# A change to a kernel

A Trainium2 kernel in Tile for eight cores. Each change is traced through the code before it is run; then its result is given, and at the end why.

## The inputs

From the reference program:

~~~python
D_MODEL = 1024
BATCH = 1
SEQ = 1024
DEPTH = 1
ATT_HEADS = 8
ATT_KV_HEADS = 2
ATT_HEAD_DIM = 64
ATT_WIDTH = ATT_HEADS * ATT_HEAD_DIM
WINDOW = 128
ATT_BLOCK = 128
N_BUCKETS = 32
MAX_DISTANCE = 128
ML_HEADS = 4
ML_DQK = 64
ML_DV = 128
ML_WIDTH = ML_HEADS * ML_DV
ML_CHUNK = 64
CONV_K = 4
D_MIX = ATT_WIDTH + ML_WIDTH
IN_SPLITS = [ATT_WIDTH, ATT_KV_HEADS * ATT_HEAD_DIM, ATT_KV_HEADS * ATT_HEAD_DIM,
             ML_HEADS * ML_DQK, ML_HEADS * ML_DQK, ML_WIDTH, ML_WIDTH, ML_HEADS, ML_HEADS]
N_IN = sum(IN_SPLITS)
SPLIT_POINTS = [int(v) for v in np.cumsum(IN_SPLITS)[:-1]]
N_GROUPS = 4
EXPERTS_PER_GROUP = 4
N_EXPERTS = N_GROUPS * EXPERTS_PER_GROUP
TOP_K = 2
D_FF_EXPERT = 512
EPS = 1e-6
kernel_name = "hymba_swa_mlstm_hier_moe"
_drawn_inputs = setup_float32
def setup_float32(seed: int = 0) -> dict:
    key = jax.random.key(0)
    ks = jax.random.split(key, 20)
    f32 = jnp.float32
    nrm = lambda k, shape, s: jax.random.normal(k, shape, f32) * s
    gate_b = jnp.concatenate([
        nrm(ks[9], (DEPTH, ML_HEADS), 0.1),
        jnp.linspace(3.0, 6.0, ML_HEADS, dtype=f32)[None, :] + nrm(ks[10], (DEPTH, ML_HEADS), 0.1)], axis=-1)
    return {
        "x": nrm(ks[0], (BATCH, SEQ, D_MODEL), 1.0),
        "rel_bias": nrm(ks[1], (N_BUCKETS, ATT_HEADS), 0.5),
        "norm_mix_g": 1.0 + nrm(ks[2], (DEPTH, D_MODEL), 0.02),
        "w_in": nrm(ks[3], (DEPTH, D_MODEL, N_IN), D_MODEL ** -0.5),
        "q_norm_g": 1.0 + nrm(ks[4], (DEPTH, ATT_HEAD_DIM), 0.02),
        "k_norm_g": 1.0 + nrm(ks[5], (DEPTH, ATT_HEAD_DIM), 0.02),
        "attn_sink": nrm(ks[6], (DEPTH, ATT_HEADS), 0.5),
        "conv_w": nrm(ks[7], (DEPTH, CONV_K, 2 * ML_HEADS * ML_DQK), CONV_K ** -0.5),
        "conv_b": nrm(ks[8], (DEPTH, 2 * ML_HEADS * ML_DQK), 0.02),
        "gate_b": gate_b,
        "mlstm_norm_g": 1.0 + nrm(ks[11], (DEPTH, ML_WIDTH), 0.02),
        "w_out": nrm(ks[12], (DEPTH, D_MIX, D_MODEL), D_MIX ** -0.5),
        "norm_ffn_g": 1.0 + nrm(ks[13], (DEPTH, D_MODEL), 0.02),
        "w_router_group": nrm(ks[14], (DEPTH, D_MODEL, N_GROUPS), D_MODEL ** -0.5),
        "b_router_group": nrm(ks[15], (DEPTH, N_GROUPS), 0.01),
        "w_router_expert": nrm(ks[16], (DEPTH, D_MODEL, N_EXPERTS), D_MODEL ** -0.5),
        "b_router_expert": nrm(ks[17], (DEPTH, N_EXPERTS), 0.01),
        "w_gate": nrm(ks[18], (DEPTH, N_EXPERTS, D_MODEL, D_FF_EXPERT), D_MODEL ** -0.5),
        "w_up": nrm(jax.random.fold_in(ks[18], 1), (DEPTH, N_EXPERTS, D_MODEL, D_FF_EXPERT), D_MODEL ** -0.5),
        "w_down": nrm(ks[19], (DEPTH, N_EXPERTS, D_FF_EXPERT, D_MODEL), D_FF_EXPERT ** -0.5),
    }
def setup_float32(seed=0):
    import zlib
    import numpy as np
    out = dict(_drawn_inputs(seed))
    spreads = {}
    factors = {'q_norm_g': 6.43,
     'k_norm_g': 6.996,
     'attn_sink': 64.0,
     'conv_b': 2.866,
     'mlstm_norm_g': 10.103,
     'b_router_group': 62.3,
     'b_router_expert': 14.593,
     'norm_ffn_g': 3.235}
    for name, (base, spread) in spreads.items():
        noise = np.random.default_rng([zlib.crc32(name.encode()), seed]).standard_normal(out[name].shape)
        drawn = base * np.exp(spread * noise) if base else spread * noise
        out[name] = __import__('jax').numpy.asarray(drawn.astype(out[name].dtype))
    for name, factor in factors.items():
        out[name] = (out[name] * factor).astype(out[name].dtype)
    return out
def setup_inputs():
    return {k: jnp.asarray(v).astype(jnp.bfloat16) for k, v in setup_float32(0).items()}
~~~

## The kernel

This version passes the check below. Parts that the changes do not touch are left out, as marked.

~~~python
import math
from contextlib import ExitStack
import ml_dtypes
import numpy as np
import concourse.bass as bass
from concourse import mybir
from concourse.replica_groups import get_cc_xor_peer_info
ACT = mybir.ActivationFunctionType
ALU = mybir.AluOpType
AX = mybir.AxisListType
BF = mybir.dt.bfloat16
F32 = mybir.dt.float32
I32 = mybir.dt.int32
U32 = mybir.dt.uint32
GROUPS = [list(range(8))]
NEG = -1.0e30
EPS = 1e-6
CAP = 256
def input_shard_spec():
    return {}
def _consts():
    p = np.arange(128)
    big = np.concatenate([np.eye(128), np.eye(128)[::-1], (p[:, None] < p[None, :]).astype(np.float64)], 1)
    small = np.zeros((4, 768), np.float32)
    for h in range(4):
        small[h, h * 128:h * 128 + 128] = -1.0
    for i in range(2):
        small[2 * i, 512 + i * 128:512 + i * 128 + 64] = 1.0
        small[2 * i + 1, 512 + i * 128 + 64:512 + i * 128 + 128] = 1.0
    return big.astype(ml_dtypes.bfloat16), small
def _bucket_onehot():
# ... lines 32 to 34 left out
    for i in range(384):
        d = int(dist[i])
        if 0 <= d < 128:
            if d < 16:
                b = d
            else:
                b = 16 + int(np.float32(np.log(np.float32(d) / np.float32(16)) / math.log(8.0)) * np.float32(16))
                b = min(b, 31)
            oh[b, i] = 1.0
    msk = np.where((dist >= 0) & (dist < 128), 0.0, NEG).astype(np.float32)
    return oh, np.broadcast_to(msk[None], (8, 384)).astype(np.float32)
def kernel(tc, ins, outs):
    nc = tc.nc
    out = outs[0]
    V, A, P, S, T = nc.vector, nc.scalar, nc.gpsimd, nc.sync, nc.tensor
# ... lines 50 to 55 left out
    for c in range(8):
        pc[c, :, :8] = (np.arange(8) < c).astype(np.float32)[None]
        pc[c, :, 8] = 1.0 if c > 0 else 0.0
        pc[c, :, 9] = 0.0 if c > 0 else NEG
    pctab = nc.inline_tensor(pc, name="pctab")
    gr_d = nc.dram_tensor("gr_d", [8, 384], BF)
    t_all = nc.dram_tensor("t_all", [1024, 1024], BF)
    zb = [nc.dram_tensor(f"zb{i}", [1024, 512], BF) for i in range(2)]
# ... lines 64 to 68 left out
    ):
        stk = ExitStack()
        sp = stk.enter_context(tc.sbuf_pool(name="ph1", bufs=1))
# ... lines 72 to 74 left out
            def __init__(self, eng):
                self.eng = eng
            def __getattr__(self, name):
                f = getattr(self.eng, name)
                if not hold[0] or not callable(f):
                    return f
                def g(*a, **k):
                    i_ = f(*a, **k)
                    if isinstance(i_, bass.BassInstruction):
                        tc.keep_in_program_order(i_)
                    return i_
                return g
        V, A, P, T = (Kept(e) for e in (nc.vector, nc.scalar, nc.gpsimd, nc.tensor))
        S = Kept(nc.sync)
        W = wp.tile([128, 8, 2312], BF, name="W")
        win = ins["w_in"][0].rearrange("(k p) n -> p k n", p=128)
        def ldw(a, b):
            return S.dma_start(out=W[:, :, a:b], in_=win[:, :, a:b])
        def after(i_, j_, sync=False):
            tc.add_manual_dep(i_.ins, j_.ins.name, mybir.DependencyInfo(mybir.DependencyClass.Sync if sync else mybir.DependencyClass.NoSync, mybir.DependencyReason.DATA), reason="order")
        hold[0] = True
        xr = gp.tile([128, 2, 1024], BF, name="xr")
        S.dma_start(out=xr[:, 1, :], in_=ins["x"][0, bass.ds(pid * 128, 128), :])
# ... lines 98 to 100 left out
        pcs = cp.tile([128, 12], F32, name="pcs")
        S.dma_start(out=pcs[:], in_=pctab[bass.ds(pid, 1), :, :].rearrange("o p f -> (o p) f"))
        ldw(1280, 1792)
        prm = cp.tile([8, 128], BF, name="prm")
        A.dma_start(out=prm[:], in_=ins["norm_mix_g"][0, :].rearrange("(k p) -> k p", p=128))
        cst = cp.tile([128, 384], BF, name="cst")
        A.dma_start(out=cst[:], in_=ctab[:, :])
        rb = cp.tile([32, 8], BF, name="rb")
        A.dma_start(out=rb[:], in_=ins["rel_bias"][:, :])
        ohs = cp.tile([32, 768], BF, name="ohs")
        A.dma_start(out=ohs[:], in_=ohtab[:, :])
        prc = cp.tile([22, 128], BF, name="prc")
        P.dma_start(out=prc[0:16, :], in_=ins["conv_w"][0].rearrange("j (m p) -> (j m) p", p=128))
        P.dma_start(out=prc[16:20, :], in_=ins["conv_b"][0, :].rearrange("(m p) -> m p", p=128))
        gbr = cp.tile([128, 8], BF, name="gbr")
# ... lines 116 to 118 left out
        mh = cp.tile([128, 12], F32, name="mh")
        gs0 = cp.tile([128, 1], F32, name="gs0")
        V.memset(mh[:], -0.5)
        A.activation(gs0[:], mh[:, 0:1], ACT.Exp)
        zero = cp.tile([128, 128], BF, name="zero")
        V.memset(zero[:], 0.0)
        ones = cp.tile([128, 128], F32, name="ones")
        V.memset(ones[:], 1.0)
        onb = cp.tile([128, 128], BF, name="onb")
        V.memset(onb[:], 1.0)
        e064 = cp.tile([128, 256], F32, name="e064")
# ... lines 130 to 132 left out
        sml = cp.tile([128, 768], F32, name="sml")
        V.memset(sml[:], 0.0)
        zt = cp.tile([128, 1024], BF, name="zt")
        V.memset(zt[:], 0.0)
        gt = sp.tile([128, 128], F32, name="gt")
        V.memset(gt[:], 0.0)
        S.dma_start(out=sml[0:4, :], in_=stab[:, :])
        vm = sp.tile([128, 4, 129], F32, name="vm")
        V.memset(vm[:, :, 128:129], 1.0)
        ux = sp.tile([128, 2, 132], F32, name="ux")
        V.memset(ux[:, :, 131:132], 0.0)
        mskT = cp.tile([128, 128], BF, name="mskT")
        P.affine_select(out=mskT[:], in_=zero[:], pattern=[[1, 128]], compare_op=ALU.is_ge, fill=NEG, base=0, channel_multiplier=-1)
        idb = cst[:, 0:128]
        flip = cst[:, 128:256]
        psn = [0]
        def ps(shape, dt=F32, tag="a", bufs=2):
            psn[0] += 1
            return pb.tile(shape, dt, name=f"ps{psn[0]}", tag=tag, bufs=bufs)
        def rsqrt_a(dst, src, scale):
            V.tensor_scalar(dst, src, scale, EPS, op0=ALU.mult, op1=ALU.add)
        def rsqrt_b(dst):
            P.tensor_tensor(dst, dst, mh[:, 0:dst.shape[1]], op=ALU.pow)
        def rsqrt(dst, src, scale):
            rsqrt_a(dst, src, scale)
            rsqrt_b(dst)
        def busy(n):
            pw = ps([128, 384], tag="s", bufs=4)
            for _ in range(n):
                T.matmul(pw[:], lhsT=idb, rhs=cst[:], start=True, stop=True)
        pp_ = ps([128, 8], BF, tag="a")
        T.transpose(pp_[:], prm[:], idb[0:8, 0:8])
        ngx = cp.tile([128, 8], F32, name="ngx")
        V.tensor_copy(ngx[:], pp_[:])
        ssx = sp.tile([128, 2], F32, name="ssx")
        rx = sp.tile([128, 2], F32, name="rx")
        junk = gp.tile([128, 1024], BF, name="junk")
        hi = sp.tile([128, 8, 256], BF, name="hi")
        lo = sp.tile([128, 8, 256], BF, name="lo")
        idft = cp.tile([128, 128], F32, name="idft")
        idf = idft[:]
        tri = cp.tile([128, 128], F32, name="tri")
        px = {}
        for b in (1, 0):
            for kk in range(2):
                px[b, kk] = ps([128, 4, 128], BF, tag="s", bufs=4)
                for k in range(4):
                    T.transpose(px[b, kk][:, k, :], xr[:, b, (kk * 4 + k) * 128:(kk * 4 + k + 1) * 128], idb)
        xg = {}
        def x_g(b, kk):
            xg[b, kk] = sp.tile([128, 4, 128], F32, name="xg", bufs=2)
            V.tensor_tensor(xg[b, kk][:], px[b, kk][:], ngx[:, kk * 4:kk * 4 + 4].unsqueeze(2).to_broadcast([128, 4, 128]), op=ALU.mult)
            A.activation(hi[:, kk * 4:kk * 4 + 4, b * 128:b * 128 + 128], xg[b, kk][:], ACT.Copy)
        def x_lo(b, kk):
            d_ = (slice(None), slice(kk * 4, kk * 4 + 4), slice(b * 128, b * 128 + 128))
            V.tensor_tensor(lo[d_], xg[b, kk][:], hi[d_], op=ALU.subtract)
# ... lines 189 to 199 left out
        grp = ps([8, 384], tag="a")
        T.matmul(grp[:], lhsT=rb[:], rhs=ohs[:, 0:384], start=True, stop=True)
        grs = cp.tile([8, 384], BF, name="grs")
        V.tensor_tensor(grs[:], grp[:], ohs[0:8, 384:768], op=ALU.add)
# ... lines 204 to 207 left out
        bias = cp.tile([128, 8, 256], BF, name="bias")
        S.dma_start(out=bias[:], in_=bass.AP(tensor=gr_d, offset=0, ap=[[1, 128], [384, 8], [1, 256]]))
        busy(4)
        def projT(pst, c0, m, toks):
            n = 0
            for k in range(8):
                for h in (hi, lo):
                    T.matmul(pst, lhsT=W[:, k, c0:c0 + m], rhs=h[:, k, toks], start=(n == 0), stop=(n == 15))
                    n += 1
        def projR(pst, c0, w, b, ks=range(8)):
            for k in ks:
                for h in (hi, lo):
                    T.matmul(pst, lhsT=h[:, k, b * 128:b * 128 + 128], rhs=W[:, k, c0:c0 + w], start=(k == 0 and h is hi), stop=(k == 7 and h is lo))
        pg = ps([128, 8], tag="b")
        projR(pg[:], 2304, 8, 1)
        busy(4)
        V.tensor_copy(idft[:], idb)
        gp8 = sp.tile([128, 8], F32, name="gp8")
        V.scalar_tensor_tensor(gp8[:], pg[:], rx[:, 1:2], gbr[:], op0=ALU.mult, op1=ALU.add)
        af = sp.tile([128, 4], F32, name="af")
        V.scalar_tensor_tensor(af[:], gp8[:, 4:8], -1.0, gp8[:, 4:8], op0=ALU.mult, op1=ALU.max)
        A.activation(af[:], af[:], ACT.Exp, scale=-1.0)
        A.activation(af[:], af[:], ACT.Ln, bias=1.0)
        A.activation(gs0[:], af[:, 0:1], ACT.Tanh)
        rsqrt(rx[:, 0:1], ssx[:, 0:1], 1.0 / 1024)
        V.tensor_tensor(tri[:], idb, cst[:, 256:384], op=ALU.add)
        pp2 = ps([128, 22], BF, tag="a")
        T.transpose(pp2[:], prc[:], idb[0:22, 0:22])
        par = cp.tile([128, 22], F32, name="par")
        V.tensor_copy(par[:], pp2[:])
        gg = cp.tile([128, 1], F32, name="gg")
        V.scalar_tensor_tensor(gg[:], par[:, 20:21], 0.125, par[:, 21:22], op0=ALU.mult, op1=ALU.mult)
        dg = sp.tile([128, 131], F32, name="dg")
        V.tensor_scalar(dg[:, 3:131], idf, rx[:, 1:2], None, op0=ALU.mult)
        V.tensor_scalar(dg[:, 0:3], idf[:, 125:128], rx[:, 0:1], pcs[:, 8:9], op0=ALU.mult, op1=ALU.mult)
        nlf = sp.tile([128, 4], F32, name="nlf")
        V.scalar_tensor_tensor(nlf[:], gp8[:, 4:8], 0.0, af[:], op0=ALU.min, op1=ALU.subtract)
        V.tensor_scalar(nlf[:], nlf[:], -1.0, None, op0=ALU.mult)
        qk = sp.tile([128, 4, 131], F32, name="qk")
        cv = sp.tile([128, 4, 128], F32, name="cv")
        en = sp.tile([128, 4, 128], F32, name="en")
        qkT = sp.tile([128, 4, 128], F32, name="qkT")
        halo = slice(125, 256)
        def conv_a(mm):
            pq = ps([128, 2, 131], tag="b")
            for m2 in range(2):
                projT(pq[:, m2, :], 768 + (mm * 2 + m2) * 128, 128, halo)
            return pq
        def conv_b(mm, pq, act):
            sl = slice(mm * 2, mm * 2 + 2)
            V.tensor_tensor(qk[:, sl, :], pq[:], rbc[:].unsqueeze(1).to_broadcast([128, 2, 131]), op=ALU.mult)
            for m in (mm * 2, mm * 2 + 1):
                if act:
                    A.activation(cv[:, m, :], qk[:, m, 0:128], ACT.Identity, scale=par[:, m:m + 1], bias=par[:, 16 + m:17 + m])
                else:
                    V.tensor_scalar(cv[:, m, :], qk[:, m, 0:128], par[:, m:m + 1], par[:, 16 + m:17 + m], op0=ALU.mult, op1=ALU.add)
        def conv_c(mm, js):
            for j in js:
                for m in (mm * 2, mm * 2 + 1):
                    wj = par[:, j * 4 + m:1 + j * 4 + m]
                    V.scalar_tensor_tensor(cv[:, m, :], qk[:, m, j:j + 128], wj, cv[:, m, :], op0=ALU.mult, op1=ALU.add)
        def conv_d(mm):
            sl = slice(mm * 2, mm * 2 + 2)
            A.activation(en[:, sl, :], cv[:, sl, :], ACT.Tanh, scale=0.5)
            V.scalar_tensor_tensor(qkT[:, sl, :], en[:, sl, :], 1.0, cv[:, sl, :], op0=ALU.add, op1=ALU.mult)
        pqk = conv_a(1)
        prb = ps([128, 131], tag="a")
        T.matmul(prb[:], lhsT=ones[:], rhs=dg[:], start=True, stop=True)
        rbc = sp.tile([128, 131], F32, name="rbc")
        V.tensor_copy(rbc[:], prb[:])
        pv = ps([128, 512], tag="b")
        projR(pv[:], 1280, 512, 1, range(0, 4))
        pnf = ps([128, 4], tag="a")
        T.matmul(pnf[:], lhsT=tri[:], rhs=nlf[:], start=True, stop=True)
        pat_ = ps([4, 132], tag="a")
        T.matmul(pat_[:, 0:128], lhsT=gp8[:, 0:4], rhs=idf, start=True, stop=False)
        T.matmul(pat_[:, 0:128], lhsT=nlf[:], rhs=tri[:], start=False, stop=True)
        T.matmul(pat_[:, 128:129], lhsT=nlf[:], rhs=ones[:, 0:1], start=True, stop=True)
        projR(pv[:], 1280, 512, 1, range(4, 8))
        apT = sp.tile([4, 132], F32, name="apT")
        nF = sp.tile([128, 4], F32, name="nF")
        ap_ = sp.tile([128, 4], F32, name="ap_")
        agr = sp.tile([4, 2], F32, name="agr")
        mloc = sp.tile([128, 4], F32, name="mloc")
        wsx = sp.tile([128, 4], F32, name="wsx")
# ... lines 293 to 297 left out
        A.activation(en[:, 2:4, :], cv[:, 2:4, :], ACT.Tanh, scale=0.5)
        V.tensor_tensor_scan(gt[0:4, :], ones[0:4, :], apT[:, 0:128], NEG, op0=ALU.mult, op1=ALU.max)
        V.tensor_copy(nF[:], pnf[:])
        V.scalar_tensor_tensor(qkT[:, 2:4, :], en[:, 2:4, :], 1.0, cv[:, 2:4, :], op0=ALU.add, op1=ALU.mult)
# ... lines 302 to 306 left out
        qkr = sp.tile([128, 12, 64], F32, name="qkr")
        vhi = sp.tile([128, 2, 128], BF, name="vhi")
        vlo = sp.tile([128, 2, 128], BF, name="vlo")
        def kv_out(b, pkv):
            A.activation(qkr[:, 8 + 2 * b:10 + 2 * b, :], pkv[:, 0:128].rearrange("p (h d) -> p h d", h=2), ACT.Copy, scale=rx[:, b:b + 1])
            A.activation(vhi[:, b, :], pkv[:, 128:256], ACT.Copy, scale=rx[:, b:b + 1])
            V.scalar_tensor_tensor(vlo[:, b, :], pkv[:, 128:256], rx[:, b:b + 1], vhi[:, b, :], op0=ALU.mult, op1=ALU.subtract)
        pgt = ps([128, 64], tag="a")
        T.matmul(pgt[:], lhsT=gt[:], rhs=idf[:, 0:64], start=True, stop=True)
        pk = ps([128, 2, 128], tag="a")
        for i in range(2):
# ... lines 318 to 322 left out
        kw = sp.tile([128, 4, 64], F32, name="kw")
# ... lines 324 to 326 left out
        for i in range(2):
            for h2 in range(2):
                h = 2 * i + h2
                T.matmul(pu[h2 * 64:h2 * 64 + 64, i, 0:129], lhsT=kw[:, h, :], rhs=vm[:, h, :], start=True, stop=True)
        pa = ps([128, 2, 2], tag="a")
        for i in range(2):
            T.matmul(pa[:, i, :], lhsT=sml[0:4, 512 + i * 128:640 + i * 128], rhs=agr[:], start=True, stop=True)
        u_i = A.activation(ux[:, :, 0:129], pu[:, :, 0:129], ACT.Copy)
        V.tensor_copy(ux[:, :, 129:131], pa[:])
        projR(pkv1[:], 512, 256, 1, range(4, 8))
        uall = sp.tile([128, 8, 264], F32, name="uall")
        with tc.collective(replica_groups=GROUPS, shared_outs=[uall[:]], sems=1) as cc:
            (rs,) = cc.sems
            inc = cc.remote_dma_broadcast_einops(uall[:], ux[:].rearrange("p a b -> p (a b)"), remote_sem=rs, repeat="R p f -> S p R f")
            cc.wait_inc(rs, inc, acquire=[uall[:]])
        kv_out(1, pkv1)
        pkv0 = ps([128, 256], tag="b")
        projR(pkv0[:], 512, 256, 0)
        kv_out(0, pkv0)
        mg = cp.tile([128, 512], BF, name="mg")
        S.dma_start(out=mg[:], in_=ins["mlstm_norm_g"][0:1, :].to_broadcast([128, 512]))
        after(ldw(1792, 2304), u_i, True)
        WO = wp.tile([128, 8, 1024], BF, name="WO")
        wo = ins["w_out"][0].rearrange("(k p) n -> p k n", p=128)
        S.dma_start(out=WO[:, 4:8, :], in_=wo[:, 4:8, :])
        sink = cp.tile([128, 8], BF, name="sink")
        S.dma_start(out=sink[:], in_=ins["attn_sink"][0:1, :].to_broadcast([128, 8]))
        S.dma_start(out=WO[:, 0:4, :], in_=wo[:, 0:4, :])
        fg = cp.tile([128, 1024], BF, name="fg")
        S.dma_start(out=fg[:], in_=ins["norm_ffn_g"][0:1, :].to_broadcast([128, 1024]))
        rbias = cp.tile([128, 20], BF, name="rbias")
        S.dma_start(out=rbias[:, 0:4], in_=ins["b_router_group"][0:1, :].to_broadcast([128, 4]))
        S.dma_start(out=rbias[:, 4:20], in_=ins["b_router_expert"][0:1, :].to_broadcast([128, 16]))
        wr = cp.tile([128, 8, 20], BF, name="wr")
        S.dma_start(out=wr[:, :, 0:4], in_=ins["w_router_group"][0].rearrange("(k p) n -> p k n", p=128))
        last = [None, S.dma_start(out=wr[:, :, 4:20], in_=ins["w_router_expert"][0].rearrange("(k p) n -> p k n", p=128))]
        def paced(**kw):
            i_ = S.dma_start(**kw)
            if last[-2] is not None:
                after(i_, last[-2], True)
            last.append(i_)
        WG, WU, WD = [], [], []
        for e in range(2):
            g = wp.tile([128, 8, 512], BF, name=f"wg{e}")
            u = wp.tile([128, 8, 512], BF, name=f"wu{e}")
            d = wp.tile([128, 4, 1024], BF, name=f"wd{e}")
            for t_, n_ in ((g, "w_gate"), (u, "w_up"), (d, "w_down")):
                src = ins[n_][0, bass.ds(pid + 8 * e, 1), :, :].rearrange("o (k p) n -> p (o k) n", p=128)
                kn = t_.shape[1] // 2
                for hf in range(2):
                    paced(out=t_[:, hf * kn:hf * kn + kn, :], in_=src[:, hf * kn:hf * kn + kn, :])
            WG.append(g), WU.append(u), WD.append(d)
        for zz in zb:
            for a in range(4):
                paced(out=zz[a * 256:a * 256 + 256, :].rearrange("(p a) d -> p (a d)", a=2), in_=zt[:])
        sq = sp.tile([128, 12, 64], F32, name="sq")
        ssq = sp.tile([128, 12], F32, name="ssq")
        qT = sp.tile([128, 4, 128], F32, name="qT")
        kT = sp.tile([128, 256], F32, name="kT")
        def norm_a(hs):
            V.reduce_sum(ssq[:, hs], sq[:, hs, :], axis=AX.X)
            rsqrt(ssq[:, hs], ssq[:, hs], 1.0 / 64)
        def norm_b(hs):
            V.tensor_tensor(qkr[:, hs, :], qkr[:, hs, :], ssq[:, hs].unsqueeze(2).to_broadcast([128, 4, 64]), op=ALU.mult)
# ... lines 391 to 405 left out
        gm = sp.tile([128, 2, 8], F32, name="gm")
        V.tensor_tensor(gm[:], ua[:, :, :, 130], pcs[:, 0:8].unsqueeze(1).to_broadcast([128, 2, 8]), op=ALU.mult)
        pf = sp.tile([128, 2, 8], F32, name="pf")
        for i in range(2):
            V.tensor_tensor_scan(pf[:, i, :], ones[:, 0:8], gm[:, i, :], 0.0, op0=ALU.mult, op1=ALU.add)
        tot = sp.tile([128, 2], F32, name="tot")
        V.tensor_copy(tot[:], pf[:, :, 7])
        val = sp.tile([128, 2, 8], F32, name="val")
        nmsk = sp.tile([128, 8], F32, name="nmsk")
# ... lines 415 to 419 left out
        mi = sp.tile([128, 2], F32, name="mi")
        V.reduce_max(mi[:], val[:], axis=AX.X)
        V.tensor_tensor(mi[:], mi[:], tot[:], op=ALU.max)
        V.tensor_tensor(val[:], val[:], mi[:].unsqueeze(2).to_broadcast([128, 2, 8]), op=ALU.subtract)
        v_i = A.activation(val[:], val[:], ACT.Exp)
# ... lines 425 to 427 left out
        for h in range(4):
            sl = slice(h * 128, h * 128 + 128)
            T.matmul(pd[:, sl], lhsT=sml[:, sl], rhs=gt[:], start=True, stop=False)
            T.matmul(pd[:, sl], lhsT=idb, rhs=mskT[:], start=False, stop=True)
        DT = sp.tile([128, 512], F32, name="DT")
        pmi = ps([128, 4], tag="a")
        T.matmul(pmi[:, 0:2], lhsT=e064[:, 0:128], rhs=mi[:], start=True, stop=True)
        T.matmul(pmi[:, 2:4], lhsT=e064[:, 128:256], rhs=mi[:], start=True, stop=True)
        for h in range(4):
            sl = slice(h * 128, h * 128 + 128)
# ... lines 438 to 440 left out
        ci = sp.tile([128, 2, 129], F32, name="ci")
        cw = sp.tile([128, 4, 129], F32, name="cw")
# ... lines 443 to 445 left out
        def cin_(i, s):
            if s == (4 if i else 0):
                V.tensor_scalar(ci[:, i, :], ua[:, i, s, 0:129], val[:, i, s:s + 1], None, op0=ALU.mult)
            else:
                V.scalar_tensor_tensor(ci[:, i, :], ua[:, i, s, 0:129], val[:, i, s:s + 1], ci[:, i, :], op0=ALU.mult, op1=ALU.add)
        P.tensor_scalar(mg[:], mg[:], 0.5, None, op0=ALU.mult)
        for i, s in ((0, 0), (1, 4), (0, 1), (1, 5), (0, 2), (1, 6), (0, 3)):
            cin_(i, s)
        mfl = sp.tile([128, 4], F32, name="mfl")
        V.tensor_tensor(mfl[:].rearrange("p (i two) -> p two i", two=2), pmi[:].rearrange("p (two i) -> p two i", two=2), nF[:].rearrange("p (i two) -> p two i", two=2), op=ALU.subtract)
        mr = sp.tile([128, 4], F32, name="mr")
        V.tensor_tensor(mr[:], mfl[:], mloc[:], op=ALU.max)
        ex = sp.tile([128, 12], F32, name="ex")
        V.tensor_tensor(ex[:, 0:4], mfl[:], mr[:], op=ALU.subtract)
        V.tensor_tensor(ex[:, 4:8], mloc[:], mr[:], op=ALU.subtract)
        V.tensor_scalar(ex[:, 8:12], mr[:], -1.0, None, op0=ALU.mult)
        A.activation(ex[:], ex[:], ACT.Exp)
        conv_b(0, pqq, True)
        norm_b(qs_[0])
        conv_c(0, (1,))
# ... lines 466 to 473 left out
        mix = gp.tile([128, 1024], F32, name="mix")
        ptq = []
        for j2 in range(2):
            ptq.append(ps([128, 2, 128], tag="a"))
            for j in range(2):
                T.transpose(ptq[j2][:, j, :], qkr[:, 4 * j2 + 2 * j:4 * j2 + 2 * j + 2, :].rearrange("p h d -> p (h d)"), idf)
            A.activation(qT[:, 2 * j2:2 * j2 + 2, :], ptq[j2][:], ACT.Copy, scale=gg[:])
        hrx = sp.tile([128, 1], F32, name="hrx")
        V.tensor_scalar(hrx[:], rx[:, 1:2], 0.5, None, op0=ALU.mult)
        og = sp.tile([128, 512], F32, name="og")
        A.activation(og[:], po[:], ACT.Tanh, scale=hrx[:])
        psc = []
        mx = sp.tile([128, 8], F32, name="mx")
        nm = sp.tile([128, 8], F32, name="nm")
        es = sp.tile([128, 8], F32, name="es")
        sm = sp.tile([128, 8], F32, name="sm")
        Pm = sp.tile([128, 8, 256], BF, name="Pm")
        PT = sp.tile([128, 16, 128], BF, name="PT")
        def softmax_a(bk):
            hs = slice(2 * bk, 2 * bk + 2)
            V.reduce_max(mx[:, hs], psc[bk][:], axis=AX.X)
            V.tensor_tensor(mx[:, hs], mx[:, hs], sink[:, hs], op=ALU.max)
            V.tensor_scalar(nm[:, hs], mx[:, hs], -1.0, None, op0=ALU.mult)
        def softmax_b(bk):
            for h in (2 * bk, 2 * bk + 1):
                A.activation(Pm[:, h, :], psc[bk][:, h % 2, :], ACT.Exp, bias=nm[:, h:h + 1], accum_out=sm[:, h:h + 1])
        def score(bk):
            psc.append(ps([128, 2, 256], tag="s", bufs=4))
            T.matmul(psc[bk][:], lhsT=flip, rhs=bias[:, 2 * bk:2 * bk + 2, :], start=True, stop=False)
            for h2 in range(2):
                h = 2 * bk + h2
                q0, j = (h // 4) * 64, h % 4
                T.matmul(psc[bk][:, h2, :], lhsT=qT[q0:q0 + 64, j, :], rhs=kT[q0:q0 + 64, :], start=False, stop=(h2 == 1))
# ... lines 507 to 509 left out
        for h in range(4):
            i, q0 = h // 2, (h % 2) * 64
            dst = pst if q0 == 0 else pst2
            T.matmul(dst[:, i * 128:i * 128 + 128], lhsT=qkT[q0:q0 + 64, 2 + i, :], rhs=qkT[q0:q0 + 64, i, :], start=True, stop=True)
        SD = sp.tile([128, 4, 128], F32, name="SD")
        for par_, src in ((0, pst), (1, pst2)):
# ... lines 516 to 519 left out
        ini = sp.tile([128, 4, 129], F32, name="ini")
        for i in range(2):
            pi_ = ps([128, 2, 129], tag="a")
            for h2 in range(2):
                h = 2 * i + h2
                T.matmul(pi_[:, h2, :], lhsT=SD[:, h, :], rhs=vm[:, h, :], start=True, stop=True)
            for h2 in range(2):
                h = 2 * i + h2
                A.activation(ini[:, h, :], pi_[:, h2, :], ACT.Copy, scale=ex[:, 4 + h:5 + h])
        nu = sp.tile([128, 4, 129], F32, name="nu")
        ssh = sp.tile([128, 4], F32, name="ssh")
        score(2)
        for h in range(4):
            i, q0 = h // 2, (h % 2) * 64
            pin = ps([128, 129], tag="b")
            T.matmul(pin[:], lhsT=qkT[q0:q0 + 64, i, :], rhs=ci[q0:q0 + 64, i, :], start=True, stop=True)
            V.scalar_tensor_tensor(nu[:, h, :], pin[:], ex[:, h:h + 1], ini[:, h, :], op0=ALU.mult, op1=ALU.add)
            A.activation(junk[:, 0:128], nu[:, h, 0:128], ACT.Square, accum_out=ssh[:, h:h + 1])
        softmax_a(1)
        score(3)
        den = sp.tile([128, 4], F32, name="den")
        V.scalar_tensor_tensor(den[:], nu[:, :, 128], -1.0, nu[:, :, 128], op0=ALU.mult, op1=ALU.max)
        V.tensor_tensor(den[:], den[:], ex[:, 8:12], op=ALU.max)
        V.scalar_tensor_tensor(den[:], den[:], EPS, den[:], op0=ALU.mult, op1=ALU.mult)
        V.scalar_tensor_tensor(den[:], ssh[:], 1.0 / 128, den[:], op0=ALU.mult, op1=ALU.add)
# ... lines 545 to 551 left out
        def split(src, c0, n, h_, l_, hT, lT):
# ... lines 553 to 555 left out
            for a, aT, E in ((h_, hT, A), (l_, lT, V)):
                pt = ps([128, n, 128], BF, tag="a" if a is h_ else "b")
                for k in range(n):
                    T.transpose(pt[:, k, :], a[:, c0 + k * 128:c0 + k * 128 + 128], idb)
                dst = aT[:, c0 // 128:c0 // 128 + n, :]
                if E is A:
                    A.activation(dst, pt[:], ACT.Copy)
                else:
                    V.tensor_copy(dst, pt[:])
        def split_half(src, half, h_, l_, hT, lT):
            split(src, half * 512, 4, h_, l_, hT, lT)
        mxh = gp.tile([128, 1024], BF, name="mxh")
        mxl = gp.tile([128, 1024], BF, name="mxl")
        mhT, mlT = W[:, :, 2048:2176], W[:, :, 2176:2304]
        def w_out(kh, nhs=(0, 1), parts=(0, 1)):
            for i_ in parts:
                m_ = (mhT, mlT)[i_]
                for nh in nhs:
                    for k in range(kh * 4, kh * 4 + 4):
                        T.matmul(px1[nh][:], lhsT=m_[:, k, :], rhs=WO[:, k, nh * 512:nh * 512 + 512], start=(k == 4 and i_ == 0), stop=(k == 3 and i_ == 1))
        split_half(mix, 1, mxh, mxl, mhT, mlT)
        softmax_a(3)
        softmax_b(3)
        V.tensor_tensor(es[:], sink[:], mx[:], op=ALU.subtract)
        A.activation(es[:], es[:], ACT.Exp)
        px1 = [ps([128, 512], tag="s", bufs=4) for _ in range(2)]
        w_out(1, (0, 1), (0,))
        V.tensor_tensor(sm[:], sm[:], es[:], op=ALU.add)
        V.reciprocal(sm[:], sm[:])
        for h4 in range(4):
            ptp = ps([128, 4, 128], BF, tag="a")
            for h2 in range(2):
                for b in range(2):
                    T.transpose(ptp[:, h2 * 2 + b, :], Pm[:, h4 * 2 + h2, b * 128:b * 128 + 128], idb)
            if h4 % 2:
                A.activation(PT[:, h4 * 4:h4 * 4 + 4, :], ptp[:], ACT.Copy)
            else:
                V.tensor_copy(PT[:, h4 * 4:h4 * 4 + 4, :], ptp[:])
        pat = ps([128, 8, 64], tag="a")
        for h in range(8):
            kv = (h // 4) * 64
            n = 0
            for b in range(2):
                for vv in (vhi, vlo):
                    T.matmul(pat[:, h, :], lhsT=PT[:, h * 2 + b, :], rhs=vv[:, b, kv:kv + 64], start=(n == 0), stop=(n == 3))
                    n += 1
        V.tensor_tensor(mix[:, 0:512].rearrange("p (h d) -> p h d", h=8), pat[:], sm[:].unsqueeze(2).to_broadcast([128, 8, 64]), op=ALU.mult)
        w_out(1, (0, 1), (1,))
        split_half(mix, 0, mxh, mxl, mhT, mlT)
        w_out(0, (0,))
        w_out(0, (1,))
        hold[0] = False
        stk.close()
        stk = ExitStack()
        sp = stk.enter_context(tc.sbuf_pool(name="ph2", bufs=1, reuse_waits="tile"))
        kp = stk.enter_context(tc.sbuf_pool(name="wrk", bufs=2, reuse_waits="tile"))
        x1 = gp.tile([128, 1024], F32, name="x1")
        tt = sp.tile([128, 1024], F32, name="tt")
        th = sp.tile([128, 1024], BF, name="th")
        tl = sp.tile([128, 1024], BF, name="tl")
        thT = sp.tile([128, 8, 128], BF, name="thT")
        tlT = sp.tile([128, 8, 128], BF, name="tlT")
        ssp = sp.tile([128, 2], F32, name="ssp")
        for nh in range(2):
            sl = slice(nh * 512, nh * 512 + 512)
            V.tensor_tensor(x1[:, sl], px1[nh][:], xr[:, 1, sl], op=ALU.add)
            V.tensor_tensor(tt[:, sl], x1[:, sl], fg[:, sl], op=ALU.mult)
            split_half(tt, nh, th, tl, thT, tlT)
        for nh in range(2):
            sl = slice(nh * 512, nh * 512 + 512)
            A.activation(junk[:, sl], x1[:, sl], ACT.Square, accum_out=ssp[:, nh:nh + 1])
        ss2 = sp.tile([128, 1], F32, name="ss2")
        V.tensor_tensor(ss2[:], ssp[:, 0:1], ssp[:, 1:2], op=ALU.add)
        rsqrt(ss2[:], ss2[:], 1.0 / 1024)
        plg = ps([128, 20], tag="a")
        n = 0
        for k in range(8):
            for m_ in (thT, tlT):
                T.matmul(plg[:], lhsT=m_[:, k, :], rhs=wr[:, k, :], start=(n == 0), stop=(n == 15))
                n += 1
        lg = sp.tile([128, 20], F32, name="lg")
        V.scalar_tensor_tensor(lg[:], plg[:], ss2[:], rbias[:], op0=ALU.mult, op1=ALU.add)
        gmx = sp.tile([128, 1], F32, name="gmx")
        V.reduce_max(gmx[:], lg[:, 0:4], axis=AX.X)
        ngm = sp.tile([128, 1], F32, name="ngm")
        V.tensor_scalar(ngm[:], gmx[:], -1.0, None, op0=ALU.mult)
        ge = sp.tile([128, 4], F32, name="ge")
        gs = sp.tile([128, 1], F32, name="gs")
        A.activation(ge[:], lg[:, 0:4], ACT.Exp, bias=ngm[:], accum_out=gs[:])
        goh = sp.tile([128, 4], F32, name="goh")
        V.tensor_scalar(goh[:], lg[:, 0:4], gmx[:], None, op0=ALU.is_ge)
        V.tensor_scalar(goh[:], goh[:], -1.0, -NEG, op0=ALU.add, op1=ALU.mult)
        em = sp.tile([128, 4, 4], F32, name="em")
        V.tensor_tensor(em[:], lg[:, 4:20].rearrange("p (g e) -> p g e", g=4), goh[:].unsqueeze(2).to_broadcast([128, 4, 4]), op=ALU.add)
        top = sp.tile([128, 8], F32, name="top")
        emf = em[:].rearrange("p g e -> p (g e)")
        V.max(top[:], emf)
        w12 = sp.tile([128, 2], F32, name="w12")
        dl = sp.tile([128, 1], F32, name="dl")
        V.tensor_tensor(dl[:], top[:, 1:2], top[:, 0:1], op=ALU.subtract)
        A.activation(dl[:], dl[:], ACT.Exp)
        V.scalar_tensor_tensor(w12[:, 0:1], dl[:], 1.0, gs[:], op0=ALU.add, op1=ALU.mult)
        V.reciprocal(w12[:, 0:1], w12[:, 0:1])
        V.tensor_tensor(w12[:, 1:2], w12[:, 0:1], dl[:], op=ALU.mult)
        comb = sp.tile([128, 16], F32, name="comb")
        c2 = sp.tile([128, 16], F32, name="c2")
        V.tensor_scalar(comb[:], emf, top[:, 0:1], w12[:, 0:1], op0=ALU.is_equal, op1=ALU.mult)
        V.tensor_scalar(c2[:], emf, top[:, 1:2], w12[:, 1:2], op0=ALU.is_equal, op1=ALU.mult)
        V.tensor_tensor(comb[:], comb[:], c2[:], op=ALU.add)
        mk = sp.tile([128, 16], BF, name="mk")
        V.tensor_scalar(mk[:], comb[:], 0.0, None, op0=ALU.is_gt)
        pps = ps([128, 32], tag="a")
        T.matmul(pps[:, 0:16], lhsT=cst[:, 256:384], rhs=mk[:], start=True, stop=True)
        T.matmul(pps[:, 16:32], lhsT=onb[:], rhs=mk[:], start=True, stop=True)
        snd = sp.tile([128, 6, 16], BF, name="snd")
        V.tensor_copy(snd[:, 2, :], comb[:])
        V.tensor_tensor(snd[:, 3, :], comb[:], snd[:, 2, :], op=ALU.subtract)
        V.tensor_copy(snd[:, 4, :], ss2[:].to_broadcast([128, 16]))
        V.tensor_tensor(snd[:, 5, :], ss2[:].to_broadcast([128, 16]), snd[:, 4, :], op=ALU.subtract)
        V.tensor_copy(snd[:, 1, :], pps[:, 16:32])
        lp = sp.tile([128, 16], F32, name="lp")
        V.scalar_tensor_tensor(lp[:], mk[:], -8192.0, pps[:, 0:16], op0=ALU.mult, op1=ALU.add)
        V.scalar_tensor_tensor(snd[:, 0, :], lp[:], 8192.0, snd[:, 1, :], op0=ALU.add, op1=ALU.subtract)
        call = sp.tile([128, 8, 96], BF, name="call")
        yall = [W[:, :, 0:512], W[:, :, 512:1024]]
        fall = [W[:, :, 1024:1536], W[:, :, 1536:2048]]
        ccs = ExitStack()
        cc = ccs.enter_context(tc.collective(replica_groups=GROUPS, shared_outs=[t_all[:, :], call[:], *yall, *fall], sems=6))
        i0 = cc.remote_dma_broadcast_einops(t_all[:, :], th[:], remote_sem=cc.sems[0], repeat="R p f -> S (R p) f")
        i1 = cc.remote_dma_broadcast_einops(call[:], snd[:].rearrange("p v e -> p (v e)"), remote_sem=cc.sems[1], repeat="R p f -> S p R f")
        cc.wait_inc(cc.sems[1], i1, acquire=[call[:]])
        cc.wait_inc(cc.sems[0], i0, acquire=[t_all[:, :]])
        A.activation(junk[0:1, 0:1], dl[0:1, :], ACT.Silu)
        my = sp.tile([128, 9, 16], F32, name="my")
        P.iota(my[:, 6, :].rearrange("p (e s) -> p e s", e=2), [[0, 2], [0, 8]], base=0, channel_multiplier=1, allow_small_or_imprecise_dtypes=True)
        P.iota(my[:, 7, :].rearrange("p (e s) -> p e s", e=2), [[0, 2], [1, 8]], base=0, channel_multiplier=0, allow_small_or_imprecise_dtypes=True)
        V.memset(my[:, 8, :], 1.0)
        io = sp.tile([128, 128], BF, name="io")
        P.iota(io[:], [[1, 128]], base=0, channel_multiplier=0, allow_small_or_imprecise_dtypes=True)
        padc = sp.tile([128, 1], F32, name="padc")
        P.iota(padc[:], [[1, 1]], base=1024, channel_multiplier=1, allow_small_or_imprecise_dtypes=True)
        pidv = V.partition_id()
        cv_ = call[:].rearrange("p s (ve c) -> p s ve c", c=8)[:, :, :, bass.ds(pidv, 1)].rearrange("p s ve o -> p s (ve o)")
        V.tensor_copy(my[:, 0:6, :].rearrange("p v (e s) -> p s (v e)", e=2), cv_)
        inc = sp.tile([128, 2, 8], F32, name="inc")
        for e in range(2):
            V.tensor_tensor_scan(inc[:, e, :], ones[:, 0:8], my[:, 1, e * 8:e * 8 + 8], 0.0, op0=ALU.mult, op1=ALU.add)
        pos = sp.tile([128, 16], F32, name="pos")
        V.tensor_tensor(pos[:], my[:, 0, :], inc[:].rearrange("p e s -> p (e s)"), op=ALU.add)
        def slots(j0, t_="m"):
            if j0:
                pj = kp.tile([128, 16], F32, name="pj" + t_, bufs=1)
                V.tensor_scalar(pj[:], pos[:], -128.0 * j0, None, op0=ALU.add)
            else:
                pj = pos
            g = kp.tile([128, 16], F32, name="g" + t_, bufs=1)
            V.tensor_scalar(g[:], pj[:], 128.0, None, op0=ALU.is_ge)
            pm = kp.tile([128, 16], F32, name="pm" + t_, bufs=1)
            V.scalar_tensor_tensor(pm[:], g[:], -128.0, pj[:], op0=ALU.mult, op1=ALU.add)
            ohm = kp.tile([128, 16, 128], BF, name="ohm", bufs=1)
            vals = kp.tile([128, 2, 7, 16], BF, name="vals", bufs=1)
            sidx = kp.tile([128, 2, 2], I32, name="sidx" + t_, bufs=1)
            gidx = kp.tile([128, 2, 2], I32, name="gidx" + t_, bufs=1)
            wsl = kp.tile([128, 2, 2], F32, name="wsl" + t_, bufs=1)
            rsl = kp.tile([128, 2, 2], F32, name="rsl" + t_, bufs=1)
            for e in range(2):
                es_ = slice(e * 8, e * 8 + 8)
                for q in range(e * 8, e * 8 + 8):
                    (P if q > 12 else V).tensor_scalar(ohm[:, q, :], io[:], pm[:, q:q + 1], None, op0=ALU.is_equal)
                if e == 0:
                    V.tensor_tensor(vals[:, 1, :, :], my[:, 2:9, :], g[:].unsqueeze(1).to_broadcast([128, 7, 16]), op=ALU.mult)
                    V.tensor_tensor(vals[:, 0, :, :], my[:, 2:9, :], vals[:, 1, :, :], op=ALU.subtract)
            for e in range(2):
                psl = ps([128, 2, 7], tag="a")
                for s_ in range(8):
                    T.matmul(psl[:], lhsT=ohm[:, e * 8 + s_, :], rhs=vals[:, :, :, e * 8 + s_], start=(s_ == 0), stop=(s_ == 7))
                sl_ = kp.tile([128, 2, 7], F32, name="sl_" + t_, bufs=1)
                V.tensor_copy(sl_[:], psl[:])
                V.scalar_tensor_tensor(gidx[:, e, :], sl_[:, :, 5], 128.0, sl_[:, :, 4], op0=ALU.mult, op1=ALU.add)
                V.tensor_tensor(rsl[:, e, :], sl_[:, :, 2], sl_[:, :, 3], op=ALU.add)
                V.tensor_tensor(wsl[:, e, :], sl_[:, :, 0], sl_[:, :, 1], op=ALU.add)
                fi = kp.tile([128, 2], F32, name="fi" + t_, bufs=1)
                V.scalar_tensor_tensor(fi[:], sl_[:, :, 5], 128.0, sl_[:, :, 4], op0=ALU.mult, op1=ALU.add)
                em1 = kp.tile([128, 2], F32, name="em1" + t_, bufs=1)
                V.tensor_scalar(em1[:], sl_[:, :, 6], -1.0, padc[:], op0=ALU.add, op1=ALU.mult)
                V.tensor_tensor(sidx[:, e, :], fi[:], em1[:], op=ALU.subtract)
            return gidx, sidx, wsl, rsl
        def gather(ix, t_="m", es_=(0, 1)):
            tgs = []
            for e in es_:
                for jj in range(2):
                    tg = kp.tile([128, 1024], BF, name="tg" + t_, bufs=4 if t_ == "m" else 2)
                    P.indirect_dma_start(out=tg[:], out_offset=None, in_=t_all[:, :], in_offset=bass.IndirectOffsetOnAxis(ap=ix[0][:, e, jj:jj + 1].bitcast(U32), axis=0))
                    tgs.append(tg)
            return tgs
        def up(e, tgs, ix, t_="m"):
            tT = kp.tile([128, 8, 256], BF, name="tT")
            for jj in range(2):
                tn = kp.tile([128, 1024], BF, name="tn")
                V.tensor_scalar(tn[:], tgs[(e * 2 if len(tgs) == 4 else 0) + jj][:], ix[3][:, e, jj:jj + 1], None, op0=ALU.mult)
                for kk in range(2):
                    pt = ps([128, 4, 128], BF, tag="a")
                    for k in range(4):
                        c0 = (kk * 4 + k) * 128
                        T.transpose(pt[:, k, :], tn[:, c0:c0 + 128], idb)
                    dst = tT[:, kk * 4:kk * 4 + 4, jj * 128:jj * 128 + 128]
                    if kk == 0:
                        A.activation(dst, pt[:], ACT.Copy)
                    else:
                        V.tensor_copy(dst, pt[:])
            hh = kp.tile([128, 4, 256], BF, name="hh" + t_, bufs=2 if t_ == "m" else 1)
            for f in range(4):
                pg = ps([128, 512], tag="s", bufs=4)
                for q, w in ((0, WG[e]), (1, WU[e])):
                    for k in range(8):
                        T.matmul(pg[:, q * 256:q * 256 + 256], lhsT=w[:, k, f * 128:f * 128 + 128], rhs=tT[:, k, :], start=(k == 0), stop=(k == 7))
                sg = kp.tile([128, 256], F32, name="sg")
                A.activation(sg[:], pg[:, 0:256], ACT.Silu)
                V.tensor_tensor(hh[:, f, :], sg[:], pg[:, 256:512], op=ALU.mult)
            return hh
        def down(nh, e, jj, hh, ix):
            py = ps([128, 512], tag="s", bufs=4)
            for f in range(4):
                T.matmul(py[:], lhsT=hh[:, f, jj * 128:jj * 128 + 128], rhs=WD[e][:, f, nh * 512:nh * 512 + 512], start=(f == 0), stop=(f == 3))
            yt = kp.tile([128, 512], BF, name="yt", bufs=4)
            if jj == 0:
                A.activation(yt[:], py[:], ACT.Copy, scale=ix[2][:, e, jj:jj + 1])
            else:
                V.tensor_scalar(yt[:], py[:], ix[2][:, e, jj:jj + 1], None, op0=ALU.mult)
            i_ = P.indirect_dma_start(
                out=zb[nh][:, :], out_offset=bass.IndirectOffsetOnAxis(ap=ix[1][:, e, jj:jj + 1].bitcast(U32), axis=0),
                in_=yt[:], in_offset=None, oob_is_err=False)
            tc.declare_no_dep(i_.ins, group=f"z{nh}", reason="rows apart")
            tc.add_to_no_dep_group(f"z{nh}", i_.ins)
        ix = slots(0)
        tgs = gather(ix)
        cmx = sp.tile([1, 1], F32, name="cmx")
        V.tensor_tensor(cmx[:], inc[0:1, 0, 7:8], inc[0:1, 1, 7:8], op=ALU.max)
        cmi = sp.tile([1, 1], I32, name="cmi")
        V.tensor_copy(cmi[:], cmx[:])
        def warm(n):
            pw = ps([128, 512], tag="s", bufs=4)
            for _ in range(n):
                T.matmul(pw[:], lhsT=idb, rhs=WD[0][:, 0, 0:512], start=True, stop=True)
        nmax = nc.values_load(cmi[0:1, 0:1], min_val=0, max_val=1024)
        with tc.If(nmax > 256):
            for j0 in (2, 4, 6):
                ix2 = slots(j0, "f")
                for e in range(2):
                    tg2 = gather(ix2, "f", (e,))
                    h2 = up(e, tg2, ix2, "f")
                    for nh in range(2):
                        for jj in range(2):
                            down(nh, e, jj, h2, ix2)
        warm(8)
        hhs = [up(e, tgs, ix) for e in range(2)]
        def send(nh):
            return cc.remote_dma_broadcast_einops(yall[nh], zb[nh][:, :], remote_sem=cc.sems[2 + nh], rearrange="R (S t) d -> S t R d")
        incs = []
        for nh in range(2):
            for e in range(2):
                for jj in range(2):
                    down(nh, e, jj, hhs[e], ix)
                if nh == 1 and e == 0:
                    incs.append(send(0))
        incs.append(send(1))
        for nh in range(2):
            cc.wait_inc(cc.sems[2 + nh], incs[nh], acquire=[yall[nh]])
        warm(8)
        fins = []
        for nh in range(2):
            sl = slice(nh * 512, nh * 512 + 512)
            fin = sp.tile([128, 512], BF, name=f"fin{nh}")
            pf_ = ps([128, 512], tag="s", bufs=4)
            for r in range(8):
                T.matmul(pf_[:], lhsT=idb, rhs=yall[nh][:, r, :], start=(r == 0), stop=(r == 7))
            V.tensor_tensor(fin[:], pf_[:], x1[:, sl], op=ALU.add)
            fins.append(fin)
            if nh == 0:
                warm(10)
        for arm in tc.SwitchCoreId([mybir.EngineType.Pool]):
            r = arm.logical % 8
            for nh in range(2):
                if r:
                    peer = get_cc_xor_peer_info(arm.logical, r, node_id_4=int(arm) // 128)
                    cc.remote_dma(fall[nh][:, r, :], fins[nh][:], remote_sem=cc.sems[4 + nh], pid=peer.peer_pid, routing_id=peer.peer_routing_id, dma_engine_mask=peer.peer_dma_mask)
                else:
                    n_in = sum(bin(get_cc_xor_peer_info(arm.logical + q, q, node_id_4=int(arm) // 128).peer_dma_mask).count("1") for q in range(1, 8))
                    cc.wait_inc(cc.sems[4 + nh], n_in, acquire=[fall[nh]])
        ccs.close()
        for nh in range(2):
            sl = slice(nh * 512, nh * 512 + 512)
            S.dma_start(out=out[0, 0:128, sl], in_=fins[nh][:])
            S.dma_start(out=out[0, 128:1024, :].rearrange("(r p) d -> p r d", p=128)[:, :, sl], in_=fall[nh][:, 1:8, :])
        stk.close()
~~~

## The check

Each version is built for the chip and then run in the instruction-level simulator with its race detector on. The run must end, and the outputs must be finite and agree with the reference within bounds. A version can fail by a data race, a semaphore race, a deadlock, NaN or inf, wrong values, a read of memory that it has not written, or a refusal by the build. The simulator fills memory that was never written with NaN and refuses most reads of bytes that still belong to an earlier tile. Tile gives a tile its slot at its first write; tiles of one tag take their slots in the order in which the code first writes them, while other ready work may be reordered; a deadlock over slots is found when the kernel is built.

## Change 1, to the kernel above

~~~diff
--- before.py
+++ after.py
@@ -765,10 +765,15 @@
                         V.tensor_copy(dst, pt[:])
             hh = kp.tile([128, 4, 256], BF, name="hh" + t_, bufs=2 if t_ == "m" else 1)
             for f in range(4):
-                pg = ps([128, 512], tag="s", bufs=4)
+                pg = pgs[f] if t_ == "m" else ps([128, 512], tag="s", bufs=4)
                 for q, w in ((0, WG[e]), (1, WU[e])):
                     for k in range(8):
-                        T.matmul(pg[:, q * 256:q * 256 + 256], lhsT=w[:, k, f * 128:f * 128 + 128], rhs=tT[:, k, :], start=(k == 0), stop=(k == 7))
+                        o_, r_ = pg[:, q * 256:q * 256 + 256], tT[:, k, :]
+                        if t_ == "m":
+                            o_, r_ = (a_.shape_from_register(wide[e][0]) for a_ in (o_, r_))
+                        m_ = T.matmul(o_, lhsT=w[:, k, f * 128:f * 128 + 128], rhs=r_, start=(k == 0), stop=(k == 7))
+                        if t_ == "m":
+                            after(m_, wide[e][1])
                 sg = kp.tile([128, 256], F32, name="sg")
                 A.activation(sg[:], pg[:, 0:256], ACT.Silu)
                 V.tensor_tensor(hh[:, f, :], sg[:], pg[:, 256:512], op=ALU.mult)
@@ -789,14 +794,20 @@
             tc.add_to_no_dep_group(f"z{nh}", i_.ins)
         ix = slots(0)
         tgs = gather(ix)
-        cmx = sp.tile([1, 1], F32, name="cmx")
-        V.tensor_tensor(cmx[:], inc[0:1, 0, 7:8], inc[0:1, 1, 7:8], op=ALU.max)
-        cmi = sp.tile([1, 1], I32, name="cmi")
+        cmx = sp.tile([1, 3], F32, name="cmx")
+        V.tensor_tensor(cmx[:, 0:1], inc[0:1, 0, 7:8], inc[0:1, 1, 7:8], op=ALU.max)
+        V.tensor_scalar(cmx[:, 1:3], inc[0:1, :, 7], 128.0, 256.0, op0=ALU.max, op1=ALU.min)
+        cmi = sp.tile([1, 3], I32, name="cmi")
         V.tensor_copy(cmi[:], cmx[:])
         def warm(n):
             pw = ps([128, 512], tag="s", bufs=4)
             for _ in range(n):
                 T.matmul(pw[:], lhsT=idb, rhs=WD[0][:, 0, 0:512], start=True, stop=True)
+        wide = []
+        for e in range(2):
+            reg = nc.tensor.shape_register(e)
+            ncol = nc.tensor.value_load(cmi[0:1, 1 + e:2 + e], min_val=128, max_val=256)
+            wide.append((reg, nc.tensor.move_shape([reg], [[(1, ncol)]])))
         nmax = nc.values_load(cmi[0:1, 0:1], min_val=0, max_val=1024)
         with tc.If(nmax > 256):
             for j0 in (2, 4, 6):
@@ -807,7 +818,11 @@
                     for nh in range(2):
                         for jj in range(2):
                             down(nh, e, jj, h2, ix2)
-        warm(8)
+        pgs = []
+        for _ in range(4):
+            pgs.append(ps([128, 512], tag="s", bufs=4))
+            for _ in range(2):
+                T.matmul(pgs[-1][:], lhsT=idb, rhs=WD[0][:, 0, 0:512], start=True, stop=True)
         hhs = [up(e, tgs, ix) for e in range(2)]
         def send(nh):
             return cc.remote_dma_broadcast_einops(yall[nh], zb[nh][:, :], remote_sem=cc.sems[2 + nh], rearrange="R (S t) d -> S t R d")
~~~

### Trace

**Step 1, the hunks.**
- Hunk 1: in `up`, the "m" path takes `pg = pgs[f]` in place of a fresh tag "s" tile. The matmul's output and moving operand take their shape from `wide[e][0]`, and each matmul gets a NoSync edge to `wide[e][1]`. The "f" path keeps `ps(..., tag="s", bufs=4)`.
- Hunk 2: `cmx` and `cmi` grow to [1, 3], with columns 1 and 2 holding clamped counts. Two shape registers are loaded on TensorE before `nc.values_load`.
- Hunk 3: `warm(8)` becomes four tag "s" tiles in `pgs`, each written by two 512-column matmuls.

**Step 2, the count.** `inc[:, e, :]` is the scan of `my[:, 1, e*8:e*8+8]`, the per-source totals that `snd[:, 1, :]` carries from the all-ones matmul, so every partition holds the same totals. Hence `inc[0:1, e, 7]` is the number of tokens for local expert e.

The new op reads `inc[0:1, :, 7]`, shape [1, 2] with step 8, and writes `cmx[:, 1:3]`, shape [1, 2]. It has one SBUF tensor input on partition 0 and two immediates, which is legal on VectorE. Max with 128 and then min with 256 gives 128 for a count of 90, 181 for 181, and 256 for 300. These are whole numbers, exact in fp32, and `V.tensor_copy(cmi[:], cmx[:])` converts all three.

Every column of `cmx` is written before that copy: column 0 by the max, columns 1 and 2 by the new op. The bounds `min_val=128, max_val=256` hold.

**Step 3, is the right column loaded?** Expert 0 loads `cmi[0:1, 1:2]` and expert 1 loads `cmi[0:1, 2:3]`. `nmax` still reads column 0, so the overflow test is unchanged. The loads are traced after the copy, and Tile records them as reads of `cmi`.

**Step 4, does the register shape fit both operands?** `[[(1, ncol)]]` is one free dim, step 1, count ncol. The output `pg[:, q*256:q*256+256]` is [128, 256] fp32 with unit step. `tT[:, k, :]` is [128, 256] bf16 with unit step. Both have a single free dim, so one register describes either, in elements.

The starts stay 0 or 256 in the bank and k*256 in `tT`. With ncol at most 256, the q = 0 output ends at column 256 or before and the q = 1 output at 512 or before. That is within one 2 KiB bank, and each half stays off the other. The Trainium skill does not say that an odd column count is illegal; its pair rule concerns 1- or 2-byte transposes, and these are fp32 matmul outputs.

**Step 5, can a matmul meet the wrong register value?** There are two registers, one per e, each set once before the If. Nothing rewrites either, so a queued matmul cannot see a later width. The opposite order, a matmul ahead of `move_shape`, is what `after(m_, wide[e][1])` excludes: `after(i_, j_)` makes i_ depend on j_, and both sit on TensorE. Between them lies the If. Its body calls `up(..., "f")`, where the `t_ == "m"` tests skip `wide` and `pgs`, so no undefined name is met although `pgs` is created later.

**Step 6, what lies in columns ncol to 255?** Take e = 0, f = 0, count 181. Two warm matmuls write all 512 columns of `pgs[0]` with `WD[0][:, 0, 0:512]`, since `lhsT=idb`. Then q = 0 writes columns 0..180 over k = 0..7 and q = 1 writes 256..436. `A.activation(sg[:], pg[:, 0:256], ACT.Silu)` reads 181..255 too; those hold finite weights written into this same tile. `pg[:, 256:512]` at 437..511 is likewise.

Does `start=True` spoil them? The Trainium skill's PSUM page says that a first matmul clears the bits over the bank × quadrants and leaves unwritten bytes with their old data, readable. No accumulating matmul of this expert touches those columns, because all eight k share one ncol. The q = 1 start clears bits under the finished q = 0 sums, but nothing is added there afterwards.

For f = 3 the same holds in `pgs[3]`. For e = 1 with width 150, columns 150..180 hold expert 0's sums and the rest the warm values, all finite. With a larger e = 1 width, the first matmul overwrites and the others add on freshly set bits.

**Step 7, does the stale tail reach the output?** A stale column c is slot c, at or above the count. In `hh` it becomes column c of the moving-token axis; `down` uses `hh[:, f, jj*128:...]` as lhsT, so slot c only makes output row c - jj*128.

For an empty slot no one-hot row with a nonzero value in `vals` matches, so `sl_` is 0. Then wsl = 0, fi = 0, em1 = (0 - 1) * (1024 + p), and sidx = 1024 + p. That is past `zb`'s 1024 rows, and the scatter has `oob_is_err=False`. The finite garbage is multiplied by zero and dropped as well. With count 90, slots 90..127 are computed and also dropped.

**Step 8, slots of tag "s".** Four `pgs` tiles take all four slots at their warm writes. The earlier holders are `px1`, read by the `x1` adds, and the tiles within the If; all end before `pgs` without needing it.

The four stay live through `up(1)`. Inside "m" `up` no other tag "s" tile is asked for; its transposes use tag "a". The first `py` of `down` waits for `pgs[0]`, whose last reader is `up(1)` at f = 0. `up(1)` needs nothing from `down`, `hh` "m" has two buffers for two experts, and `tT` has two. There is no cycle.

**Step 9, reuse between experts.** `up(1)` f = 0 writes `pgs[0]` while ScalarE and VectorE may still read it for e = 0. Formerly a new tile gave a slot wait; now it is a write after reads on one tile, which Tile's tracking orders by whole bank. Bank collisions between TensorE writes and ScalarE or VectorE reads are covered by the same tracking. The read of `pg` by `A.activation` follows both the warm and the narrow writes, and matmuls complete in program order.

How the tracker sizes a register-shaped operand is not in the printed lines; the static slice under it spans the maximum, 256.

**Step 10, removed lines.** The dropped `warm(8)` had no wait written in it. The eight new matmuls keep the same operands, `idb` and `WD[0]`, already loaded. SBUF growth is a few bytes per partition.

**Step 11, weighing.** No fault followed from the traced lines. The riskiest new access is ScalarE's read of `pg[:, 0:256]` beyond ncol, closed by `T.matmul(pgs[-1][:], lhsT=idb, rhs=WD[0][:, 0, 0:512], start=True, stop=True)`. The remaining doubt is the builder's handling of shape registers across the If. The forecast is a pass.

Verdict before the run: it passes the check (chance of passing: 79 in 100).

### Result

The version passed the check.

## Why change 1 passed

A near version read memory that it had not written, or went out of bounds:

~~~text
concourse.bass_interp.WorkerFailure: Worker process crashed during simulation: 1 (exit code 1), 2 (exit code 1), 3 (exit code 1), 4 (exit code 1), 5 (exit code 1), 6 (exit code 1), 7 (exit code 1), 8 (exit code 1)
Worker 1 raised RuntimeError: Attempt to read data for psum tensor ps144_2321 (id: 144) accessed memory that's potentially conflicting with
- ps45_762 (line 151, id: 45)
(The other workers' errors are in this exception's `raised`, and on stderr.)
~~~

From that version to this one:

~~~diff
--- before.py
+++ after.py
@@ -766,5 +766,5 @@
             hh = kp.tile([128, 4, 256], BF, name="hh" + t_, bufs=2 if t_ == "m" else 1)
             for f in range(4):
-                pg = ps([128, 512], tag="s", bufs=4)
+                pg = pgs[f] if t_ == "m" else ps([128, 512], tag="s", bufs=4)
                 for q, w in ((0, WG[e]), (1, WU[e])):
                     for k in range(8):
@@ -819,5 +819,9 @@
                         for jj in range(2):
                             down(nh, e, jj, h2, ix2)
-        warm(8)
+        pgs = []
+        for _ in range(4):
+            pgs.append(ps([128, 512], tag="s", bufs=4))
+            for _ in range(2):
+                T.matmul(pgs[-1][:], lhsT=idb, rhs=WD[0][:, 0, 0:512], start=True, stop=True)
         hhs = [up(e, tgs, ix) for e in range(2)]
         def send(nh):
~~~

The narrow matmuls write only ncol columns of each half, while `A.activation(sg[:], pg[:, 0:256], ACT.Silu)` and the product with `pg[:, 256:512]` still read all 256. The place most likely to break is therefore the tail beyond ncol.

In the near version `pg = ps([128, 512], tag="s", bufs=4)` made a fresh tile for each f, written only by the narrow matmuls. `warm(8)` wrote another tile, `pw`. The tail bytes of `pg` still belonged to an earlier user of the bank, and the read was refused: "Attempt to read data for psum tensor ps144_2321 ... potentially conflicting with - ps45_762". The message names the pair of tiles but not the reading instruction; likely it is the Silu or the product after it.

Here `pg = pgs[f]`, and `T.matmul(pgs[-1][:], lhsT=idb, rhs=WD[0][:, 0, 0:512], start=True, stop=True)` writes all 512 columns of that same tile first. The Trainium skill's PSUM page says that `first_mm` clears bits over the bank and leaves bytes the matmul does not write, so the finite tail survives both narrow groups.

A slot at or beyond the count matches no one-hot row with a nonzero value in `vals`: its weight is 0 and its `sidx` is 1024 + p, outside `zb`'s 1024 rows, with `oob_is_err=False`. The tail never reaches the output.

The trace in hindsight. The forecast was right. Step 6 decided it: the tail columns hold values written into the same tile by the full-width warm matmuls. Step 7 then kept them out of `zb`.

The recount agrees: widths 128, 181 and 256 for counts 90, 181 and 300, four tag "s" slots, two matmuls per tile, `sidx` 1024 + p.

Step 9 left open how the tracker sizes a register-shaped operand, and step 11 the shape registers across the If. The pass settles, for this build and this simulator run, that neither is refused or reported as a race. Step 4's odd column count on a chip was not run.

To carry over. When a matmul's width becomes a register value while its PSUM readers stay full width, check that something writes the remaining columns in that very tile, not merely in the same tag, and that those columns cannot reach the output.
